# A change to a kernel

A Trainium2 kernel in raw Bass. Each change is traced through the code before it is run; then its result is given, and at the end why.

## The inputs

From the reference program:

~~~python
D_MODEL = 1024
BATCH = 1
SEQ = 1024
DEPTH = 1
DEC_BATCH = 1
DEC_SEQ = 64
PAST_LEN = 512
CHUNK = 64
CONV_W = 4
D_RNN = 1024
RG_BLOCKS = 8
RG_BW = D_RNN // RG_BLOCKS
RG_C = 8.0
D_ML = 2 * D_MODEL
H_ML = 8
DH_IN = D_ML // H_ML
DK = 128
DV = 256
D_FF = 4 * D_MODEL
EPS = 1e-6
IN_SIZES = (D_RNN, D_RNN, D_ML, D_ML, H_ML, H_ML, D_MODEL, D_MODEL)
D_IN_TOTAL = 2 * D_RNN + 2 * D_ML + 2 * H_ML + 2 * D_MODEL
kernel_name = 'hawk_mlstm_parallel_streaming_step'
~~~

The reference program's inputs, by name, type and shape:

~~~text
x_prompt: float32 [1, 1024, 1024]
x_sample: float32 [1, 64, 1024]
state_rglru_conv: float32 [1, 1, 3, 1024]
state_rglru_h: float32 [1, 1, 1024]
state_mlstm_conv: float32 [1, 1, 3, 2048]
state_mlstm_C: float32 [1, 1, 8, 256, 128]
state_mlstm_n: float32 [1, 1, 8, 128]
state_mlstm_m: float32 [1, 1, 8]
norm_mix: float32 [1, 1024]
w_in: float32 [1, 1024, 8208]
b_if: float32 [1, 16]
conv_rglru_w: float32 [1, 4, 1024]
conv_rglru_b: float32 [1, 1024]
rglru_wa: float32 [1, 8, 128, 128]
rglru_ba: float32 [1, 1024]
rglru_wx: float32 [1, 8, 128, 128]
rglru_bx: float32 [1, 1024]
rglru_lambda: float32 [1, 1024]
conv_mlstm_w: float32 [1, 4, 2048]
conv_mlstm_b: float32 [1, 2048]
mlstm_wq: float32 [1, 8, 256, 128]
mlstm_wk: float32 [1, 8, 256, 128]
mlstm_wv: float32 [1, 8, 256, 256]
w_branch_a: float32 [1, 1024, 1024]
w_branch_b: float32 [1, 2048, 1024]
w_out: float32 [1, 1024, 1024]
norm_mlp: float32 [1, 1024]
w_mlp_up: float32 [1, 1024, 4096]
w_mlp_down: float32 [1, 4096, 1024]
norm_final: float32 [1024]
~~~

## The kernel

This version passes the check below. Parts that the changes do not touch are left out, as marked.

~~~python
from contextlib import ExitStack
import numpy as np
import concourse.bass as bass
from concourse import mybir
F32 = mybir.dt.float32
F32R = mybir.dt.float32r
ACT = mybir.ActivationFunctionType
ALU = mybir.AluOpType
P = 128
D_MODEL = 1024
SEQ = 1024
DEC_SEQ = 64
# ... lines 13 to 22 left out
KB = D_MODEL // P
# ... lines 24 to 31 left out
NCH = SEQ // CH + 1
# ... lines 33 to 36 left out
CLEN = [CH] * (NCH - 1) + [DEC_SEQ]
CHUNK = 512
# ... lines 39 to 46 left out
W_HEAD = W_Z0 + 4
PER_HEAD = 10
LAST_HEAD = HEADS - 1
W_GB = W_HEAD + PER_HEAD * LAST_HEAD + 2
GBS = KB - 1
W_OUT = W_GB + 2 * GBS
# ... lines 53 to 57 left out
D_GB = D_HEAD + D_PER_HEAD * HEADS - 4
D_EARLY = D_GB
B_GROUPS = 2
B_UNITS = 4 * B_GROUPS
D_OUT = D_GB + 2 * KB
# ... lines 63 to 72 left out
A_HD, B_HD = A_X0 + 2, B_X0 + 2
A_GB, B_GB = A_HD + 4 * LAST_HEAD + 2, B_HD + 4 * LAST_HEAD + 2
A_WO, B_WO = A_GB + (GBS + 1) // 2, B_GB + GBS // 2
# ... lines 76 to 79 left out
POOL_BLOCKS = (4, 0, 0)
# ... lines 81 to 86 left out
FORMS = 7
B11, T1, T2, B21, T3, B22, T4 = range(FORMS)
P5, P6, P2, P7, P1, P3, P4 = range(1, FORMS + 1)
# ... lines 90 to 92 left out
ALL_GROUPS = UP_GROUPS + DOWN_GROUPS
# ... lines 94 to 96 left out
QUARTERS = 7
# ... lines 98 to 136 left out
XC, R, I, TH, G, SQ, H, GG = range(8)
# ... lines 138 to 144 left out
HB = COLS // 2
HBT = ((0, 274), (274, HB))
B_FIRST, B_SECOND = slice(0, HB), slice(HB, COLS)
# ... lines 148 to 157 left out
def build(nc, x_t, small_d, rowmask_d, w_d, c0_d, rows_d, mixa_d, y_d, conv_d, hlast_d, c_d, n_d, m_d):
# ... lines 159 to 161 left out
    sem = lambda name: outer.enter_context(nc.semaphore(name))
# ... lines 163 to 178 left out
    w_raw = sb("w_raw", [P, 2, CHUNK])
    w_hi = sb("w_hi", [P, 2, CHUNK], F32R)
    w_lo = sb("w_lo", [P, 2, CHUNK], F32R)
# ... lines 182 to 259 left out
        tmp = sb_in(st, "tmp", [P, 4, COLS])
# ... lines 261 to 292 left out
    raw11, raw12, raw21 = w_raw[:, 0, :], w_raw[:, 1, :], rstd[:, 0:CHUNK]
    raw22s = [rstd[:, CHUNK:2 * CHUNK], raw22[:]]
    w_his = [w_hi[:, 0, :], w_hi[:, 1, :], hi2[:], hi3[:]]
    w_los = [w_lo[:, 0, :], w_lo[:, 1, :], lo2[:], lo3[:]]
# ... lines 297 to 299 left out
    res_t = [tmp[:, 0, 0:HALF]] * 3 + [tmp[:, 2, 0:HALF]]
    res_s = [tmp[:, 1, 0:HALF]] * 3 + [stage[:, 0, 0:HALF]]
    last_t3 = stage[:, 2, 0:HALF]
    squares = [tmp[:, 2, 0:MC]] * (KB - 1) + [stage[:, 1, 0:MC]]
    def as2(ap):
        return ap.rearrange("p (a b) -> p a b", a=2)
# ... lines 306 to 311 stand in the diff
    kz = bc[:, 2, :]
    vt3 = vt[:].rearrange("p (c v) -> p c v", v=VW)
    conv1, conv2 = vt[:, 0:COLS], vt[:, COLS:2 * COLS]
    s_small, s_rowmask, s_raw0, s_raw1 = sem("small_in"), sem("rowmask_in"), sem("raw0_in"), sem("raw1_in")
    s_raw = [s_raw0, s_raw1]
    s_x = [sem(f"x_in{j}") for j in range(KB)]
    s_whi, s_wlo = sem("chunk_hi"), sem("chunk_split")
    s_chunk = sem("chunk_multiplied")
    s_drA, s_drB = sem("slot_a_drained"), sem("slot_b_drained")
    s_dr = [s_drA, s_drB]
# ... lines 322 to 325 left out
    s_sq, s_ssum, s_norm, s_std, s_rstd, s_nhi, s_nlo = [sem(n) for n in (
# ... lines 327 to 347 left out
    m_one, m_z, m_oe = sem("ml_v_ones"), sem("ml_z"), sem("ml_o_out")
# ... lines 349 to 363 left out
    w_add, v_hi, v_lo = sem("weights_combined"), sem("weight_form_hi"), sem("weight_form_split")
    s_mm, s_snap, s_q = sem("product_done"), sem("partial_copied"), sem("quarter_out")
# ... lines 366 to 460 left out
    def b_index(t, product):
        q = FORMS * t + product
        if t == B_UNITS - 1 and product in (P3, P4):
            q -= 1
        return q
# ... lines 466 to 469 left out
    def b_weights(q):
        last = (b_index(B_UNITS - 1, P7), b_index(B_UNITS - 1, P3))
# ... lines 472 to 478 left out
    def loop(eng, n, body):
        with eng.Fori(0, n) as i:
            body(i)
    @block.sync
    def _(sp):
        sp.dma_start(w_raw[:, 0, :], w_d[0]).then_inc(s_raw[0], 16)
        sp.dma_start(small[:, S_GAIN:], small_d[:, S_GAIN:]).then_inc(s_x[0], 16)
        for j in range(KB):
            sp.dma_start(acc[:, j, :], x_t[j]).then_inc(s_x[j], 16)
            if j == 0:
                sp.dma_start(w_raw[:, 1, :], w_d[2]).then_inc(s_raw[1], 16)
            elif j == 1:
                sp.wait_ge(s_raw[0], 16)
                sp.dma_start(third_raw[:], w_d[1]).then_inc(s_raw[0], 16)
            elif j == 2:
                sp.wait_ge(s_raw[1], 16)
                sp.dma_start(fourth_raw[:], w_d[3]).then_inc(s_raw[1], 16)
            elif j == 3:
                sp.dma_start(small[:, 0:S_GAIN], small_d[:, 0:S_GAIN]).then_inc(s_small, 16)
        def fetch(j, c, at):
            src = w_d[at:at + 1] if isinstance(at, int) else w_d[bass.ds(sp.snap(at), 1)]
            sp.wait_ge(s_wlo, j - 1)
            sp.dma_start(w_raw[:, c, :], src.rearrange("a p m -> p (a m)")).then_inc(s_raw[c], 16)
# ... lines 502 to 545 left out
        def b_load(f):
            sp.dma_start(b_form[f][1][:].bitcast(F32), y_forms_d[B_AT[f], :, 0:4, :]).then_inc(s_x[f + 1], 16)
# ... lines 548 to 554 left out
        sp.wait_ge(s_chunk, W_GB)
# ... lines 556 to 569 left out
        sp.wait_ge(m_oe, NCH * HEADS)
        gb_fetch(10, 2 * GBS)
        sp.wait_ge(s_wlo, W_GB + 13)
        b_raw(raw11, 0, 0, r_raw11)
        sp.wait_ge(s_chunk, W_GB + 12)
        b_load(B21)
        b_load(T3)
        sp.wait_ge(s_wlo, W_GB + 14)
        b_raw(raw12, 0, 1, r_raw12)
        b_raw(b_raw22[1][:], 1, 3, r_raw22[1])
        sp.wait_ge(s_chunk, W_GB + 14)
        b_load(B22)
        b_load(T4)
        for t in range(1, B_UNITS + 1):
            if t < B_UNITS:
                if t > 1:
                    sp.wait_ge(v_lo, b_index(t - 2, P4) + 1)
                    b_raw(b_raw22[t % 2][:], t, 3, r_raw22[t % 2])
                sp.wait_ge(w_add, 4 * t - 1)
                b_raw(raw11, t, 0, r_raw11)
                sp.wait_ge(v_lo, b_index(t - 1, P7) + 1)
                b_raw(b_raw21[:], t, 2, r_raw21)
                sp.wait_ge(w_add, 4 * t)
                b_raw(raw12, t, 1, r_raw12)
            if t == 1:
                sp.wait_ge(g_st, 16 * KB)
                b_row_load(0)
                sp.wait_ge(ao_st[0], 16 * KB // 2)
                sp.wait_ge(ao_st[1], 16 * KB // 2)
                b_row_load(1)
# ... lines 600 to 613 stand in the diff
        fetch(W_OUT + 2, 0, D_OUT + 1)
        fetch(W_OUT + 3, 1, D_OUT + KB + 1)
        with sp.Fori(1, KB // 2) as j:
            for n in range(2):
                for q in range(2):
                    fetch(4 * j + (W_OUT + 2 * n + q), q, 2 * j + (D_OUT + KB * n + q))
        def late22_11(group, r):
# ... lines 621 to 625 left out
            else:
                sp.wait_ge(v_lo, FORMS * (u - 2) + P4 + 1 + B_PRODUCTS)
            raw(raw22s[r % 2], second + 1, r_raw22[r % 2])
            if start and r == 0:
                sp.wait_ge(s_wlo, W_MLP - 1)
            else:
                sp.wait_ge(w_add, 4 * u - 1 + B_ADDS)
            raw(raw11, first, r_raw11)
        def late21_12(group, r):
            u, start = 4 * group + r, isinstance(group, int) and group == 0
            first, second = weights_at(group, r)
            if not (start and r == 0):
                sp.wait_ge(v_lo, index(group, r, P7) - FORMS + 1 + B_PRODUCTS)
            raw(raw21, second, r_raw21)
            if start and r == 0:
                sp.wait_ge(s_wlo, W_MLP)
            else:
                sp.wait_ge(w_add, 4 * u + B_ADDS)
# ... lines 644 to 651 left out
        def first_weights():
# ... lines 653 to 655 left out
            sp.wait_ge(s_chunk, W_MLP)
            late_forms(0)
            sp.wait_ge(w_add, 3 + B_ADDS)
# ... lines 659 to 663 left out
            sp.wait_ge(v_lo, index(0, 1, P7) - FORMS + 1 + B_PRODUCTS)
            raw(raw21, second, r_raw21)
            late_form(2, 1)
            sp.wait_ge(w_add, 4 + B_ADDS)
# ... lines 668 to 671 left out
        def up_weights(group):
            for r in range(4):
                u = 4 * group + r
                first = 32 * group + (D_MLP + 2 * r)
                sp.wait_ge(v_lo, index(group, r, P4) - 2 * FORMS + 1 + B_PRODUCTS)
                raw(raw22s[r % 2], first + 9, r_raw22[r % 2])
                sp.wait_ge(w_add, 4 * u - 1 + B_ADDS)
                raw(raw11, first, r_raw11)
                sp.wait_ge(v_lo, index(group, r, P7) - FORMS + 1 + B_PRODUCTS)
                raw(raw21, first + 8, r_raw21)
                sp.wait_ge(w_add, 4 * u + B_ADDS)
# ... lines 683 to 710 left out
        for c in range(2 * KB):
            if c < 2:
                sp.wait_ge(w_add, 4 * UNITS - 1 + c + B_ADDS)
            elif c < 4:
                sp.wait_ge(v_lo, index(ALL_GROUPS - 1, 3, P7) + 1 + B_PRODUCTS)
            else:
                sp.wait_ge(s_wlo, W_MLP + c - 3)
# ... lines 718 to 723 left out
        for t, (lo, hi) in enumerate(LAST_TILES[:-1]):
            parts = [(f_yv, slice(POOL_BLOCKS[t], KB))] + ([(f_yp, slice(0, POOL_BLOCKS[t]))] if t == 0 else [])
            for done, js in parts:
                sp.wait_ge(done, t + 1)
                for c0, c1, at in ((lo, min(hi, SEQ), lo), (SEQ, hi, SAMPLE0)):
                    if c0 < c1:
                        sp.dma_start(y_d[js, :, at:at + c1 - c0].rearrange("j p c -> p j c"), acc[:, js, c0:c1])\
                            .then_inc(s_out, 16)
        for piece in (0, 2):
            last_rows(sp, piece)
        sp.wait_ge(s_out, 16 * (4 + TILES + 2 + LAST_PIECES))
        sp.wait_ge(m_cout, 32 * HEADS + 16)
    @block.gpsimd
    def _(pool):
        nc.gpsimd.memset(ones[:], 1.0).then_inc(s_const, 1)
# ... lines 739 to 747 stand in the diff
            nc.gpsimd.tensor_tensor(w_lo[:, c, :], w_raw[:, c, :], w_hi[:, c, :].bitcast(F32),
                                    ALU.subtract).then_inc(s_wlo, 1)
        split(0, 0, True)
        split(1, 0, True)
        pool.wait_ge(s_whi, 3)
        nc.gpsimd.tensor_tensor(third_lo[:], third_raw[:], third_hi[:].bitcast(F32), ALU.subtract).then_inc(s_wlo, 1)
        pool.wait_ge(s_whi, 4)
        nc.gpsimd.tensor_tensor(fourth_lo[:], fourth_raw[:], fourth_hi[:].bitcast(F32), ALU.subtract).then_inc(s_wlo, 1)
        pool.wait_ge(s_ssum, KB - 1)
        pool.wait_ge(s_chunk, 2)
        split(0, 2, True)
        split(1, 2, True)
        def both(i):
            split(0, i + 3, False)
            split(1, i + 3, False)
        loop(pool, W_HEAD // 2 - 3, both)
        def y_sum(h, n):
# ... lines 765 to 770 left out
            elif n > 1:
                pool.wait_ge(t_sum, 4 * h + (1 if n == 2 else 3))
            nc.gpsimd.tensor_tensor(out, x, y, ALU.subtract).then_inc(t_sum, 1)
        def head_chunks(h):
            j = (PER_HEAD // 2) * h + W_HEAD // 2
            for p in range(3):
                split(0, j + p, False)
                split(1, j + p, False)
# ... lines 779 to 788 stand in the diff
            split(0, j, False)
            split(1, j, False)
        def b_weight_lo(q, src):
            s = b_weights(q)
            pool.wait_ge(v_hi, q + 1)
            nc.gpsimd.tensor_tensor(b_los[s], src, b_his[s].bitcast(F32), ALU.subtract).then_inc(v_lo, 1)
        def b_combine(out, x, y, op):
            nc.gpsimd.tensor_tensor(out, x, y, op).then_inc(w_add, 1)
# ... lines 797 to 800 left out
        def b_sum3(t):
            pool.wait_ge(r_raw11, 32 * t + 32)
            pool.wait_ge(w_add, 4 * t + 1)
            b_combine(b_raw21[:], raw11, b_raw21[:], ALU.subtract)
        def b_sum2(t):
            pool.wait_ge(v_lo, b_index(t, P5) + 1)
            b_combine(b_sum[:], b_sum[:], raw11, ALU.subtract)
        def b_sum4(t):
            pool.wait_ge(r_raw12, 32 * t + 32)
            pool.wait_ge(v_lo, b_index(t, P6) + 1)
            b_combine(b_sum[:], raw12, b_sum[:], ALU.subtract)
        def b_next(t):
            b_sum1(t)
            b_sum3(t)
            b_weight_lo(b_index(t, P5), b_sum[:])
            b_sum2(t)
            b_weight_lo(b_index(t, P6), b_sum[:])
            b_weight_lo(b_index(t, P2), raw12)
        b_weight_lo(0, raw11)
        b_next(0)
        for t in range(B_UNITS):
            final = t == B_UNITS - 1
            b_sum4(t)
            b_weight_lo(b_index(t, P7), b_raw21[:])
            if not final:
                b_weight_lo(b_p1(t + 1), raw11)
            b_weight_lo(b_index(t, P3), b_sum[:])
            b_weight_lo(b_index(t, P4), b_raw22[t % 2][:])
# ... lines 829 to 841 stand in the diff
            nc.gpsimd.tensor_tensor(w_los[s], src, w_his[s].bitcast(F32), ALU.subtract).then_inc(v_lo, 1)
        def combine(out, a, b, op):
            nc.gpsimd.tensor_tensor(out, a, b, op).then_inc(w_add, 1)
        def sum1(group, r):
            u = 4 * group + r
            pool.wait_ge(r_raw21, 16 * u + 16 + B_RAWS)
            pool.wait_ge(r_raw22[r % 2], 32 * group + (16 * (r // 2) + 16) + B_RAWS // 2)
            combine(wsum[:], raw21, raw22s[r % 2], ALU.add)
        def sum3(group, r):
            pool.wait_ge(r_raw11, 16 * (4 * group + r) + 16 + B_RAWS)
            pool.wait_ge(w_add, 4 * (4 * group + r) + 1 + B_ADDS)
            combine(raw21, raw11, raw21, ALU.subtract)
        def sum2(group, r):
            pool.wait_ge(v_lo, index(group, r, P5) + 1 + B_PRODUCTS)
            combine(wsum[:], wsum[:], raw11, ALU.subtract)
        def sum4(group, r):
            pool.wait_ge(r_raw12, 16 * (4 * group + r) + 16 + B_RAWS)
            pool.wait_ge(v_lo, index(group, r, P6) + 1 + B_PRODUCTS)
            combine(wsum[:], raw12, wsum[:], ALU.subtract)
        def unit(group, r, final=False):
# ... lines 862 to 867 left out
            if not final:
                pool.wait_ge(v_lo, index(group, r, P3) + 1 + B_PRODUCTS)
# ... lines 870 to 877 left out
        def first_unit():
# ... lines 879 to 884 left out
            pool.wait_ge(v_lo, index(0, 0, P3) + 1 + B_PRODUCTS)
# ... lines 886 to 892 left out
        nc.gpsimd.tensor_tensor(w_los[0], raw11, w_his[0].bitcast(F32), ALU.subtract).then_inc(v_lo, 1)
# ... lines 894 to 896 left out
        pool.wait_ge(s_chunk, W_MLP)
# ... lines 898 to 912 left out
        for c in range(2 * KB):
            hi_c, lo_c = down_weights(c)
            pool.wait_ge(s_whi, W_MLP + c + 1)
            nc.gpsimd.tensor_tensor(lo_c, last_raws[c % 4], hi_c.bitcast(F32), ALU.subtract).then_inc(s_wlo, 1)
# ... lines 917 to 922 left out
    def _(pe):
        def weight_block(slot, k, last_k, chunk, ws, off, last, rhs_hi, rhs_lo, before=None, done=None, parts=None):
            if chunk is not None:
                pe.wait_ge(s_wlo, chunk + 1)
            if before is not None:
                before(k)
            hi, lo = (w[:, off:off + P] for w in parts or (w_hi[:, ws, :], w_lo[:, ws, :]))
            terms = list(enumerate(((hi, rhs_hi), (hi, rhs_lo), (lo, rhs_hi))))
            order = [(n, t) for n in range(3) for t in range(TILES)]
            for n, t in order:
                w, r = terms[n][1]
                mm = nc.tensor.matmul(slots[slot][:, t, :], w, r(k)[:, t * TW:(t + 1) * TW],
                                      start=(k == 0 and n == 0), stop=(k == last_k and n == 2))
            if last:
                mm.then_inc(s_chunk, 1)
            elif k == last_k and done is not None:
                mm.then_inc(done, 1)
        def product(slot, blocks, rhs_hi, rhs_lo, before=None, done=None):
# ... lines 941 to 963 left out
        def first_block():
            hi, lo = w_hi[:, 0, 0:P], w_lo[:, 0, 0:P]
            pe.wait_ge(s_nhi, 1)
            pe.wait_ge(s_wlo, 1)
            for n, (w, x) in enumerate(((hi, u_hi), (lo, u_hi), (hi, u_lo))):
                if n == 2:
                    pe.wait_ge(s_nlo, 1)
# ... lines 971 to 973 left out
        def first_xr(k):
            pe.wait_ge(s_nlo, k + 1)
# ... lines 976 to 993 left out
        def rg(i, first=False):
# ... lines 995 to 1017 left out
        with pe.Fori(1, KB // 2) as i:
            rg(i)
        pe.wait_ge(s_drA, A_G)
        product(0, full(W_EARLY), *U)
        pe.wait_ge(s_drB, B_G)
        product(1, full(W_GATES), *U)
        def ao(i):
            for half in range(2):
                pe.wait_ge(s_dr[half], (A_AO, B_AO)[half] + i)
# ... lines 1027 to 1036 stand in the diff
        pe.wait_ge(w_act, ROWS_ACT)
        for r, row in enumerate((EE, MASK)):
            for c in range(NCH):
                o = (r * NCH + c) * HEADS
                mm = nc.tensor.transpose(ps[:, 6, o:o + HEADS], acc[0:HEADS, row, KEY0[c]:KEY0[c] + CH],
                                         small[0:HEADS, S_ID:S_ID + HEADS])
        mm.then_inc(w_tr, 1)
        pair_of(W_Z0, A_X0 + 1, B_X0 + 1)
        def head(h, final=False):
            c0, a0, b0 = W_HEAD + PER_HEAD * h, A_HD + 4 * h, B_HD + 4 * h
            C = (lambda k: xc_hi[:, k, :], lambda k: xc_lo[:, k, :])
            pe.wait_ge(s_drA, a0)
            product(0, [(c0, 0, 0, False), (None, 0, P, False)], *C,
                    before=lambda k: pe.wait_ge(m_clo, 2 * h + k + 1), done=s_k_mm)
            pe.wait_ge(s_drB, b0)
            product(1, [(None, 0, 2 * P, False), (None, 0, 3 * P, True)], *C)
            pe.wait_ge(s_wlo, c0 + 2)
            pe.wait_ge(s_drA, a0 + 1)
            def scores(c):
                if c == 0:
                    pe.wait_ge(w_colz, 1)
                    pe.wait_ge(s_drB, b0 + 1)
                elif c == 1:
                    pe.wait_ge(s_drA, a0 + 2)
# ... lines 1061 to 1077 left out
            mm.then_inc(s_chunk, 1)
# ... lines 1079 to 1081 left out
            for c in range(NCH):
# ... lines 1083 to 1091 left out
                else:
                    if c == 1:
                        pe.wait_ge(s_drB, b0 + 2)
# ... lines 1095 to 1098 left out
                if c >= 2:
                    pe.wait_ge(m_oe, NCH * h + c - 1)
                state = None if c == 0 else csm if c == NCH - 1 else cst[:, c % 2, :]
                for j in range(2):
                    out = ps[:, 3 + c % 2, j * P:j * P + n]
                    nc.tensor.matmul(out, vt3[:, c, j * P:(j + 1) * P], sw[:, c % 2, 0:n],
                                     start=True, stop=state is None)
                    if state is not None:
                        nc.tensor.matmul(out, state[:, j * P:(j + 1) * P], bc[:, 1, t0:t0 + n],
                                         start=False, stop=True)
                if c:
                    pe.wait_ge(m_z, (NCH - 1) * h + c)
                nc.tensor.matmul(ps[:, 3 + c % 2, 2 * P:2 * P + n], ones[:], (zw if c else sw)[:, c % 2, 0:n],
                                 start=True, stop=True).then_inc(m_o_mm, 1)
# ... lines 1113 to 1121 stand in the diff
        for i in range(GBS - 2):
            pe.wait_ge(s_dr[i % 2], (A_GB, B_GB)[i % 2] + i // 2)
            product(i % 2, full(W_GB + 2 * i), *U)
        for c in range(4):
            i = GBS - 2 + c % 2
            if c < 2:
                pe.wait_ge(s_dr[i % 2], (A_GB, B_GB)[i % 2] + i // 2)
            for k in range(4):
                weight_block(i % 2, 4 * (c // 2) + k, KB - 1, W_GB + 2 * (GBS - 2) + c if k == 0 else None, c % 2, k * P,
                             k == 3, *U)
        def b_multiply(q, f, group):
            s, out = b_weights(q), b_pairs[b_slot(q)]
            pe.wait_ge(v_lo, q + 1)
# ... lines 1135 to 1142 left out
            mm.then_inc(s_mm, 1)
        b_multiply(0, B11, 0)
        pe.wait_ge(s_drA, A_WO)
        for t in range(B_UNITS):
            group, final = t // 4, t == B_UNITS - 1
            if t:
                pe.wait_ge(s_q, QUARTERS * t - 2)
# ... lines 1150 to 1152 left out
            else:
                pe.wait_ge(s_drB, B_WO)
            b_multiply(b_index(t, P6), T2, group)
            if t:
                pe.wait_ge(s_q, QUARTERS * t - 1)
            b_multiply(b_index(t, P2), B21, group)
            if t:
                pe.wait_ge(s_q, QUARTERS * t)
            else:
                pe.wait_ge(s_snap, 1)
            b_multiply(b_index(t, P7), T3, group)
            pe.wait_ge(s_q, QUARTERS * t + 2)
            if not final:
                b_multiply(b_p1(t + 1), B11, (t + 1) // 4)
            b_multiply(b_index(t, P3), B22, group)
            pe.wait_ge(s_q, QUARTERS * t + 3)
# ... lines 1169 to 1183 stand in the diff
                product(half, full(W_OUT + 4 * i + 2 * half), *A)
        def multiply(group, r, product, ready):
            s, f, out = slot_of(group, r, product), OPERAND[product], bank(group, r, product)
            pe.wait_ge(v_lo, index(group, r, product) + 1 + B_PRODUCTS)
            for k in range(4):
                if ready is not None:
# ... lines 1190 to 1196 left out
            mm.then_inc(s_mm, 1)
# ... lines 1198 to 1207 left out
        def unit(group, r, ready, ready_next, final=False):
            u = 4 * group + r
            start = isinstance(group, int) and group == 0
            if not (start and r == 0):
                pe.wait_ge(s_q, QUARTERS * u - 2 + B_QUARTERS)
            multiply(group, r, P5, ready)
            if not (start and r == 0):
                pe.wait_ge(s_snap, u + 1 + B_UNITS)
            multiply(group, r, P6, ready)
            if not (start and r == 0):
                pe.wait_ge(s_q, QUARTERS * u - 1 + B_QUARTERS)
            multiply(group, r, P2, ready)
            if start and r == 0:
                pe.wait_ge(s_snap, 1 + B_UNITS)
            else:
                pe.wait_ge(s_q, QUARTERS * u + B_QUARTERS)
            multiply(group, r, P7, ready)
            pe.wait_ge(s_q, QUARTERS * u + 2 + B_QUARTERS)
            if not final:
                multiply(group, r, P1, ready_next)
            if start and r in (1, 2):
                pe.wait_ge(s_q, QUARTERS * u + 3 + B_QUARTERS)
                mean_square(group, r)
            multiply(group, r, P3, ready)
            pe.wait_ge(s_q, QUARTERS * u + 3 + B_QUARTERS)
# ... lines 1233 to 1245 left out
        def group_of(group, first, following_first=None, final=False):
            for r in range(4):
                unit(group, r, first if r == 0 else None, following_first if r == 3 else None,
                     final=final and r == 3)
        pe.wait_ge(s_drA, A_ML)
        pe.wait_ge(v_lo, 1 + B_PRODUCTS)
        for k in range(4):
            pe.wait_ge(s_nlo, LO_AT[0, B11, k])
# ... lines 1254 to 1258 left out
        mm.then_inc(s_mm, 1)
# ... lines 1260 to 1280 left out
        for n in range(LAST_BANKS):
            if n % 2 == 0:
                pe.wait_ge(s_q, QUARTERS * (UNITS - 1) + (3, 5)[n // 2] + B_QUARTERS)
            for k in range(KB):
                if n == 0:
                    pe.wait_ge(s_nhi, HI_LAST + k + 1)
                if k % 4 == 0:
                    pe.wait_ge(s_whi, W_MLP + 2 * n + k // 4 + 1)
                last_term(n, k, 0, k == 0, False)
        for n in range(LAST_BANKS):
            for k in range(KB):
                if k % 4 == 0:
                    pe.wait_ge(s_wlo, W_MLP + 2 * n + k // 4 + 1)
                last_term(n, k, 1, False, False)
        for k in range(0, KB, 2):
            pe.wait_ge(s_nlo, LO_LAST + k + 2)
# ... lines 1297 to 1301 left out
        for q in range(LAST_BANKS, KB * TILES):
            t, n = q // KB, q % KB
            pe.wait_ge(f_prod, q - LAST_BANKS + 1)
            for k in range(KB):
                if t == 0 and k % 4 == 0:
                    pe.wait_ge(s_wlo, W_MLP + 2 * n + k // 4 + 1)
# ... lines 1308 to 1320 left out
    def _(act):
        def a(out, in_, f, inc, **kw):
            nc.scalar.activation(out, in_, f, **kw).then_inc(inc, 1)
# ... lines 1324 to 1328 left out
        for j in range(KB):
# ... lines 1330 to 1334 left out
            if j in (2, 3):
                act.wait_ge(s_raw[j - 2], 32)
# ... lines 1337 to 1418 left out
        for half in range(2):
            ga_load(half, half)
        def ao(i, half, last=False):
# ... lines 1422 to 1469 left out
        for half in range(2):
# ... lines 1471 to 1476 left out
        def head(h, last):
            c0 = W_HEAD + PER_HEAD * h
# ... lines 1479 to 1500 left out
            nc.scalar.activation(vt3[:, 0:6, 0:DV], some_v(0, 6), ACT.Copy).then_inc(s_drA, 1)
            act.wait_ge(s_va, 2 * h + 2)
            nc.scalar.activation(vt3[:, 6:7, 0:DV], some_v(3, 1), ACT.Copy).then_inc(m_vt6, 1)
            act.wait_ge(s_chunk, c0 + 2)
            nc.scalar.activation(vt3[:, 7:NCH, 0:DV], some_v(4, NCH - 7), ACT.Copy).then_inc(s_drB, 1)
# ... lines 1506 to 1538 left out
        def gb_out(i):
            act.wait_ge(s_dr[i % 2], (A_GB, B_GB)[i % 2] + i // 2 + 1)
# ... lines 1541 to 1546 left out
        def b_load(f):
            act.dma_start(b_form[f][1][:].bitcast(F32), y_forms_d[B_AT[f], :, 4:8, :]).then_inc(s_x[f + 1], 16)
        def b_weight_hi(q, src):
            if q >= 4:
                act.wait_ge(s_mm, q - 3)
# ... lines 1552 to 1566 left out
        act.wait_ge(w_add, 1)
        act.wait_ge(s_chunk, W_GB + 13)
# ... lines 1569 to 1571 left out
        act.wait_ge(w_add, 3)
        act.wait_ge(s_chunk, W_GB + 14)
# ... lines 1574 to 1578 left out
        def b_copy1(t):
            act.wait_ge(s_mm, b_p1(t) + 1)
            if t > 4:
                act.wait_ge(b_acc, 4 * (t - 5) + 2)
            elif t:
                act.wait_ge(s_q, QUARTERS * (t - 1) + 3)
            a(b_snap1[:], b_pairs[b_slot(b_p1(t))], ACT.Copy, s_snap)
        def mix_hi(n):
            act.wait_ge(f_row, 2 * n + 2)
            a(act_hi[:, n, :], acc[:, n, :], ACT.Copy, s_nhi)
        def b_step(t, step):
            if (t, step) == (0, 1):
                b_form_hi(0, B22)
            elif (t, step) == (0, 2):
                b_form_hi(0, T4)
            elif (t, step) == (2, 5):
                act.wait_ge(y_st, 32 * HEADS)
                act.wait_ge(t_st, 16 * HEADS)
                b_load(B11)
            elif t == 3 and step in (1, 2, 3):
                if step == 1:
                    b_form_hi(1, B11)
                act.wait_ge(s_mm, b_index(3, (P5, P6, P2)[step - 1]) + 1)
                b_load((T1, T2, B21)[step - 1])
                if step == 3:
                    b_form_hi(1, T1)
            elif (t, step) == (3, 4):
                act.wait_ge(s_mm, b_index(3, P7) + 1)
                b_load(T3)
                b_form_hi(1, T2)
            elif (t, step) == (3, 5):
                b_form_hi(1, B21)
            elif (t, step) == (3, 6):
                act.wait_ge(s_mm, b_index(3, P3) + 1)
                b_load(B22)
                b_form_hi(1, T3)
            elif (t, step) == (4, 0):
                act.wait_ge(s_mm, b_index(3, P4) + 1)
                b_load(T4)
            elif (t, step) == (4, 1):
                b_form_hi(1, B22)
            elif (t, step) == (4, 2):
                b_form_hi(1, T4)
        b_copy1(0)
        for t in range(B_UNITS):
            final = t == B_UNITS - 1
            act.wait_ge(w_add, 4 * t + 2)
# ... lines 1626 to 1630 left out
            b_step(t, 1)
            act.wait_ge(w_add, 4 * t + 4)
            b_weight_hi(b_index(t, P3), b_sum[:])
            b_step(t, 2)
            act.wait_ge(r_raw22[t % 2], 32 * (t // 2) + 32)
            b_weight_hi(b_index(t, P4), b_raw22[t % 2][:])
            b_step(t, 3)
            if not final:
                act.wait_ge(w_add, 4 * t + 5)
                b_weight_hi(b_index(t + 1, P5), b_sum[:])
                b_step(t, 4)
                b_copy1(t + 1)
                act.wait_ge(w_add, 4 * t + 7)
                b_weight_hi(b_index(t + 1, P6), b_sum[:])
                b_step(t, 5)
# ... lines 1646 to 1652 stand in the diff
            load(x_t, ROWS[half], tmp[:, half, :], g_in[half])
        def half_hi(f, j, src, n):
            a(form[f][0][:, j, :], src, ACT.Copy, s_nhi, scale=gain2(n))
        def w_form(group, r, product, src):
            q, s = index(group, r, product), slot_of(group, r, product)
            act.wait_ge(s_mm, q - WSLOTS + 1 + B_PRODUCTS)
            a(w_his[s], src, ACT.Copy, v_hi)
# ... lines 1660 to 1665 left out
        def upper(j):
            p, n = 2 * j, j
            act.wait_ge(s_dr[0], A_WO + j + 1)
# ... lines 1669 to 1678 left out
        def lower_hi(j):
            n = 4 + j
            act.wait_ge(s_dr[1], B_WO + j + 1)
# ... lines 1682 to 1684 left out
        def lower(j):
# ... lines 1686 to 1695 left out
            act.wait_ge(s_nlo, LO_AT[0, T2, j])
# ... lines 1697 to 1717 left out
        act.wait_ge(s_chunk, W_MLP - 1)
        a(w_his[0], raw11, ACT.Copy, v_hi)
        act.wait_ge(w_add, 1 + B_ADDS)
        act.wait_ge(s_chunk, W_MLP)
        a(w_his[1], wsum[:], ACT.Copy, v_hi)
        lower_hi(3)
        act.wait_ge(w_add, 3 + B_ADDS)
# ... lines 1725 to 1730 left out
        act.wait_ge(w_add, 2 + B_ADDS)
# ... lines 1732 to 1734 left out
        act.wait_ge(s_mm, 1 + B_PRODUCTS)
# ... lines 1736 to 1753 left out
        def relu2(group, r, i):
            u, ap = 4 * group + r, hid_out(group, r)[(0, 3)[i]]
            act.wait_ge(s_q, QUARTERS * u + (3, 4)[i] + B_QUARTERS)
# ... lines 1757 to 1797 left out
        def last_weight(c):
            if c in (0, 1, 6):
                act.wait_ge(s_mm, index(ALL_GROUPS - 1, 3, {0: P2, 1: P7, 6: P3}[c]) + 1 + B_PRODUCTS)
            elif c == 10:
                act.wait_ge(s_mm, PRODUCTS + B_PRODUCTS)
# ... lines 1803 to 1956 left out
        def final(t, n):
# ... lines 1958 to 1979 left out
    def _(dve):
# ... lines 1981 to 2190 left out
        def xm(h, chunk, drained, between=lambda step: None, first=False):
# ... lines 2192 to 2231 left out
        def z_out(h, chunk):
            for cb in range(2):
                dve.wait_ge(s_chunk, chunk + 2 * cb + 2)
# ... lines 2235 to 2242 left out
        def head(h, last):
            c0, a0, b0 = W_HEAD + PER_HEAD * h, A_HD + 4 * h, B_HD + 4 * h
# ... lines 2245 to 2257 left out
            dve.wait_ge(s_drB, b0 + 1)
# ... lines 2259 to 2269 left out
            for c in range(NCH):
# ... lines 2271 to 2283 left out
                if c + 1 < NCH:
                    t1, n1 = COL0[c + 1], CLEN[c + 1]
# ... lines 2286 to 2300 left out
            dve.wait_ge(m_oe, NCH * (h + 1))
# ... lines 2302 to 2320 left out
        def gb_out(i):
            dve.wait_ge(s_chunk, W_GB + 2 * i + 2 + (i == GBS - 2))
# ... lines 2323 to 2345 left out
        def b_quarter(t, product, out, part, count):
            q = b_index(t, product)
            dve.wait_ge(s_mm, q + 1)
            dve.wait_ge(s_q, QUARTERS * t + count)
            tt(out, b_pairs[b_slot(q)], part, ALU.add, s_q)
        def b_added(t, part, n, half, count, done):
            dve.wait_ge(s_q, QUARTERS * t + count)
            tt(acc[:, n, half], acc[:, n, half], part, ALU.add, b_acc)
            dve.wait_ge(b_acc, 4 * (t - 4) + done)
        def mix_row(n):
            for k in (2 * n, 2 * n + 1):
                buf, done, count = b_row_buf(k)
                dve.wait_ge(done, count)
                if k:
                    dve.wait_ge(f_row, k)
                tt(acc[:, n, :], acc[:, n, :], buf, (ALU.mult, ALU.add)[k % 2], f_row)
        def mix_lo(n):
            dve.wait_ge(s_nhi, KB + n + 1)
            tt(act_lo[:, n, :], acc[:, n, :], act_hi[:, n, :].bitcast(F32), ALU.subtract, s_nlo)
        def b_step(t, step):
            made = {(0, 1): (B22,), (0, 2): (T4,), (3, 1): (B11,), (3, 3): (T1, T2), (3, 4): (B21,), (3, 5): (T3,),
                    (4, 1): (B22,), (4, 2): (T4,)}
            for f in made.get((t, step), ()):
# ... lines 2369 to 2375 stand in the diff
            b_quarter_part = (b_index(t, P6), b_index(t, P5))
            dve.wait_ge(s_mm, b_quarter_part[0] + 1)
            dve.wait_ge(s_snap, t + 1)
            if t:
                dve.wait_ge(s_q, QUARTERS * t)
            tt(s2, b_pairs[b_slot(b_quarter_part[0])], s1, ALU.add, s_q)
            dve.wait_ge(s_mm, b_quarter_part[1] + 1)
            dve.wait_ge(s_q, QUARTERS * t + 1)
            tt(b_snap4, b_pairs[b_slot(b_quarter_part[1])], s2, ALU.add, s_q)
            b_step(t, 1)
            if t < 4:
                if t == 0:
                    dve.wait_ge(g_st, 16 * KB)
                b_quarter(t, P2, acc[:, n0, B_FIRST], s1, 2)
                b_step(t, 2)
                b_quarter(t, P7, acc[:, n1, B_SECOND], b_snap4, 2)
                b_quarter(t, P7, s2, s2, 1)
                b_step(t, 3)
                b_quarter(t, P3, acc[:, n0, B_SECOND], b_snap4, 2)
                b_step(t, 4)
# ... lines 2396 to 2424 stand in the diff
        def lo_scaled(f, j, src, n):
            dve.wait_ge(s_nhi, HI_AT[0, f, j])
            stt(form[f][1][:, j, :], src, gain2(n), form[f][0][:, j, :].bitcast(F32), ALU.mult, ALU.subtract, s_nlo)
        def lo_plain(f, j, src):
            dve.wait_ge(s_nhi, HI_AT[0, f, j])
            tt(form[f][1][:, j, :], src, form[f][0][:, j, :].bitcast(F32), ALU.subtract, s_nlo)
# ... lines 2431 to 2438 left out
        def res_out(p):
            n, half = ROWS[p], p % 2
            dve.wait_ge(s_chunk, W_OUT + 2 * p + 2 + (p == 0))
# ... lines 2442 to 2447 left out
            dve.wait_ge(s_dr[half], (A_WO, B_WO)[half] + p // 2 + 1)
# ... lines 2449 to 2494 left out
        def mm_done(group, r, product):
            dve.wait_ge(s_mm, index(group, r, product) + 1 + B_PRODUCTS)
        def partials(group, r):
            u = 4 * group + r
            mm_done(group, r, P6)
            dve.wait_ge(s_snap, u + 1 + B_UNITS)
            tt(as2(snap2[:]), bank(group, r, P6), as2(snap1[:]), ALU.add, s_q)
            mm_done(group, r, P5)
            dve.wait_ge(s_q, QUARTERS * u + 1 + B_QUARTERS)
            tt(as2(snap4), bank(group, r, P5), as2(snap2[:]), ALU.add, s_q)
        def quarter(group, r, product, out, part, count):
            mm_done(group, r, product)
            dve.wait_ge(s_q, QUARTERS * (4 * group + r) + count + B_QUARTERS)
# ... lines 2508 to 2510 left out
        def relu2(group, r, i):
            u, ap = 4 * group + r, hid_out(group, r)[(1, 2)[i]]
            dve.wait_ge(s_q, QUARTERS * u + (6, 7)[i] + B_QUARTERS)
# ... lines 2514 to 2543 left out
        def up_unit(group, r, prev, extra=None):
# ... lines 2545 to 2548 left out
            dve.wait_ge(s_q, QUARTERS * (4 * group + r) + B_QUARTERS)
# ... lines 2550 to 2666 left out
        for group in range(UP_GROUPS + 1, ALL_GROUPS):
            for r in range(4):
                u, part1, part2 = 4 * group + r, snap1[:], snap2[:]
                final = (group, r) == (ALL_GROUPS - 1, 3)
# ... lines 2671 to 2855 left out
~~~

## The check

Each version is built for the chip and then run in the instruction-level simulator with its race detector on. The run must end, and the outputs must be finite and agree with the reference within bounds. A version can fail by a data race, a semaphore race, a deadlock, NaN or inf, wrong values, a read of memory that it has not written, or a refusal by the build. The simulator fills memory that was never written with NaN and refuses most reads of bytes that still belong to an earlier tile. The race detector takes semaphore waits and drains, with what follows from them, as order. Queue order serves between TensorE's matmuls and transposes, except in the row-tile case below; on another engine it does not order a compute instruction's write after an earlier compute instruction's read, whatever the distance. It also counts as data races, when nothing orders them, two engines on one PSUM bank and 32-partition quadrant, reads included; two matmuls from different row tiles of one tiling mode into one bank and quadrant; and two Pool instructions in which different Q7 cores both read or both write the same 16 partitions, the cores being counted from each operand's start partition. A wait on an engine's compute instruction covers its earlier compute instructions. Most reads of SBUF or PSUM bytes last written under another tensor's name are refused, padding included.

## Change 1, to the kernel above

~~~diff
--- before.py
+++ after.py
@@ -306,6 +306,10 @@
     b_form = {B11: b_high[0], T1: b_high[1], T2: b_high[2], B21: b_low[0], B22: b_low[1], T3: b_low[2], T4: b_low[3]}
     b_his = [w_hi[:, 0, :], w_hi[:, 1, :], b_hi2[:], b_hi3[:], b_hi4[:], b_hi5[:]]
     b_los = [w_lo[:, 0, :], w_lo[:, 1, :], b_lo2[:], b_lo3[:], b_lo4[:], b_lo5[:]]
+    out_his, out_los = ([w[:, c, :] for c in range(2)] for w in (w_hi, w_lo))
+    out_spare = b_form[T3][0][:].rearrange("p a b -> p (a b)")
+    out_his += [out_spare[:, j * CHUNK:(j + 1) * CHUNK] for j in range(2)]
+    out_los += [out_spare[:, j * CHUNK:(j + 1) * CHUNK] for j in range(2, 4)]
     b_pairs = [ps[:].rearrange("p a b -> p (a b)")[:, 1024 * j + 238:1024 * j + 238 + HB] for j in range(4)]
     b_snap4 = small[:, 0:HB]
     y_quarters = z_rows.rearrange("p a (b c) -> p (a b) c", b=2)
@@ -600,14 +604,15 @@
                 b_row_load(2)
             if t > 5:
                 n = t - 6
+                if t == B_UNITS:
+                    sp.wait_ge(w_add, 4 * B_UNITS - 1)
+                    fetch(W_OUT, 0, D_OUT)
+                    sp.wait_ge(w_add, 4 * B_UNITS)
+                    sp.wait_ge(v_lo, b_index(B_UNITS - 1, P2) + 1)
+                    fetch(W_OUT + 1, 1, D_OUT + KB)
                 for k in range(4 * n + 3, min(4 * n + 7, 12)):
                     sp.wait_ge(f_row, k - 2)
                     b_row_load(k)
-        sp.wait_ge(w_add, 4 * B_UNITS - 1)
-        fetch(W_OUT, 0, D_OUT)
-        sp.wait_ge(w_add, 4 * B_UNITS)
-        sp.wait_ge(v_lo, b_index(B_UNITS - 1, P2) + 1)
-        fetch(W_OUT + 1, 1, D_OUT + KB)
         sp.wait_ge(s_mm, b_index(B_UNITS - 1, P2) + 1)
         for k in range(12, 16):
             b_row_load(k)
@@ -739,9 +744,11 @@
         nc.gpsimd.memset(eps_c[:], EPS).then_inc(s_const, 1)
         one = ones[:, 0:1].broadcast_to([P, CHUNK])
         pool.wait_ge(s_const, 1)
-        def split(c, j, first):
+        def split(c, j, first, free=None):
             pool.wait_ge(s_raw[c], 16 * j + 16)
-            if not first:
+            if free is not None:
+                pool.wait_ge(s_chunk, free)
+            elif not first:
                 pool.wait_ge(s_chunk, 2 * j + c - 1)
             nc.gpsimd.tensor_tensor(w_hi[:, c, :], w_raw[:, c, :], one, ALU.mult).then_inc(s_whi, 1)
             pool.wait_ge(s_whi, 2 * j + c + 1)
@@ -779,10 +786,10 @@
             y_sum(h, 0)
             split(0, j + 3, False)
             y_sum(h, 1)
+            split(1, j + 3, False)
             y_sum(h, 2)
-            split(1, j + 3, False)
+            split(0, j + 4, False)
             y_sum(h, 3)
-            split(0, j + 4, False)
             split(1, j + 4, False)
         loop(pool, HEADS, head_chunks)
         for j in range(W_GB // 2 + 4, W_OUT // 2):
@@ -829,13 +836,15 @@
             if not final:
                 pool.wait_ge(v_lo, b_index(t, P3) + 1)
                 b_next(t + 1)
+        for c in range(4):
+            pool.wait_ge(s_whi, W_OUT + c + 1)
+            nc.gpsimd.tensor_tensor(out_los[c], w_raw[:, c % 2, :], out_his[c].bitcast(F32), ALU.subtract)\
+                .then_inc(s_wlo, 1)
         for c in range(2):
-            pool.wait_ge(s_mm, (b_index(B_UNITS - 2, P4), b_index(B_UNITS - 1, P5))[c] + 1)
-            split(c, W_OUT // 2, False)
-        def out_chunks(i):
-            split(0, i + (W_OUT // 2 + 1), False)
-            split(1, i + (W_OUT // 2 + 1), False)
-        loop(pool, KB - 1, out_chunks)
+            split(c, W_OUT // 2 + 2, True, W_OUT + c + 1)
+        with pool.Fori(3, KB) as i:
+            split(0, i + W_OUT // 2, False)
+            split(1, i + W_OUT // 2, False)
         def lo(group, r, product, src):
             q, s = index(group, r, product), slot_of(group, r, product)
             pool.wait_ge(v_hi, q + 1 + B_PRODUCTS)
@@ -1027,10 +1036,12 @@
                 product(half, full(W_WPA + 4 * i + 2 * half), lambda k: ya_hi[:, k, :], lambda k: ya_lo[:, k, :],
                         before=lambda k: pe.wait_ge(r_ylo, k + 1 + FREE))
         loop(pe, KB // 2, ao)
-        def pair_of(chunk, a, b):
+        def pair_of(chunk, a, b, out=None):
             pe.wait_ge(s_drA, a)
             product(0, full(chunk), *U)
             pe.wait_ge(s_drB, b)
+            if out is not None:
+                pe.wait_ge(m_oe, out)
             product(1, full(chunk + 2), *U)
         pair_of(W_X0, A_X0, B_X0)
         pe.wait_ge(w_dve, ROWS_DVE)
@@ -1113,9 +1124,10 @@
                 if c + 2 < NCH:
                     scores(c + 2)
             pe.wait_ge(m_c, NCH * h + NCH)
-            pe.wait_ge(m_oe, NCH * h + NCH)
-            if not final:
-                pair_of(c0 + 2, a0 + 2, b0 + 2)
+            if final:
+                pe.wait_ge(m_oe, NCH * h + NCH)
+            else:
+                pair_of(c0 + 2, a0 + 2, b0 + 2, NCH * h + NCH)
                 pair_of(c0 + 6, a0 + 3, b0 + 3)
         loop(pe, LAST_HEAD, head)
         head(LAST_HEAD, True)
@@ -1169,15 +1181,15 @@
             b_multiply(b_index(t, P4), T4, group)
         A = (lambda k: act_hi[:, k, :], lambda k: act_lo[:, k, :])
         pe.wait_ge(s_q, QUARTERS * B_UNITS - 1)
-        for c in range(4):
-            half = c % 2
-            if c < 2:
-                pe.wait_ge(s_dr[half], (A_WO, B_WO)[half])
-            if c == 1:
-                pe.wait_ge(s_q, QUARTERS * B_UNITS)
-            for k in range(4):
-                weight_block(half, 4 * (c // 2) + k, KB - 1, W_OUT + c if k == 0 else None, half, k * P, k == 3, *A,
-                             before=lambda k: pe.wait_ge(s_nlo, KB + k + 1))
+        for k in range(KB):
+            for half in range(2):
+                c = 2 * (k // 4) + half
+                if k == 0:
+                    pe.wait_ge(s_dr[half], (A_WO, B_WO)[half])
+                    if half:
+                        pe.wait_ge(s_q, QUARTERS * B_UNITS)
+                weight_block(half, k, KB - 1, W_OUT + c if k % 4 == 0 else None, half, (k % 4) * P, k % 4 == 3, *A,
+                             before=lambda k: pe.wait_ge(s_nlo, KB + k + 1), parts=(out_his[c], out_los[c]))
         with pe.Fori(1, KB // 2) as i:
             for half in range(2):
                 pe.wait_ge(s_dr[half], (A_WO, B_WO)[half] + i)
@@ -1646,7 +1658,21 @@
                 act.wait_ge(r_raw12, 32 * t + 64)
                 b_weight_hi(b_index(t + 1, P2), raw12)
                 b_step(t, 6)
-        for n in range(KB):
+        def out_hi(c):
+            act.wait_ge(s_raw[c % 2], 16 * (W_OUT // 2 + c // 2) + 16)
+            last = B_UNITS - 1
+            act.wait_ge(s_mm, (b_index(last - 1, P4), b_index(last, P5), b_index(last, P7), b_index(last, P7))[c] + 1)
+            a(out_his[c], w_raw[:, c % 2, :], ACT.Copy, s_whi)
+        out_hi(0)
+        mix_hi(0)
+        mix_hi(1)
+        out_hi(1)
+        mix_hi(2)
+        mix_hi(3)
+        mix_hi(4)
+        out_hi(2)
+        out_hi(3)
+        for n in range(5, KB):
             mix_hi(n)
         act.wait_ge(s_nlo, KB + KB)
         for half in range(2):
@@ -2369,7 +2395,8 @@
                 b_form_lo(int(t > 0), f)
             if t >= 5 and step == 1:
                 mix_row(2 * (t - 5))
-                mix_row(2 * (t - 5) + 1)
+                if t < B_UNITS - 1:
+                    mix_row(2 * (t - 5) + 1)
         s1, s2 = b_snap1[:], b_snap2[:]
         for t in range(B_UNITS):
             n0, n1 = 2 * (t % 4), 2 * (t % 4) + 1
@@ -2396,29 +2423,31 @@
                 b_quarter(t, P4, acc[:, n1, B_FIRST], s2, 5)
                 b_step(t, 5)
             else:
+                final = t == B_UNITS - 1
                 b_quarter(t, P2, s1, s1, 2)
+                b_step(t, 2)
                 b_added(t, s1, n0, B_FIRST, 3, 1)
-                b_step(t, 2)
+                if final:
+                    mix_lo(0)
                 b_quarter(t, P7, s1, b_snap4, 2)
                 b_quarter(t, P7, s2, s2, 1)
-                b_added(t, s1, n1, B_SECOND, 4, 2)
-                b_step(t, 3)
-                if t == B_UNITS - 1:
-                    for n in range(4):
+                if not final:
+                    b_added(t, s1, n1, B_SECOND, 4, 2)
+                b_quarter(t, P3, b_snap4, b_snap4, 2)
+                if final:
+                    b_added(t, s1, n1, B_SECOND, 4, 2)
+                    b_quarter(t, P4, s2, s2, 5)
+                    for n in range(1, 5):
                         mix_lo(n)
-                b_quarter(t, P3, b_snap4, b_snap4, 2)
+                    mix_row(5)
+                    mix_lo(5)
                 b_added(t, b_snap4, n0, B_SECOND, 6, 3)
-                b_step(t, 4)
-                if t == B_UNITS - 1:
-                    mix_lo(4)
-                    mix_lo(5)
-                    mix_row(6)
-                b_quarter(t, P4, s2, s2, 5)
+                if not final:
+                    b_quarter(t, P4, s2, s2, 5)
                 b_added(t, s2, n1, B_FIRST, 7, 4)
-                b_step(t, 5)
-        mix_row(7)
-        mix_lo(6)
-        mix_lo(7)
+        for n in (6, 7):
+            mix_row(n)
+            mix_lo(n)
         dve.wait_ge(m_cout, 32 * HEADS + 16)
         V.memset(tmp[:, 3, :], 0.0).then_inc(s_zero, 1)
         dve.wait_ge(s_zero, 1)
~~~

### Trace

1. The hunks in order.
 - Names: `out_his`/`out_los`; chunks 0 and 1 are the `w_hi`/`w_lo` halves, chunks 2 and 3 are four 512-column pieces of `b_form[T3][0]`.
 - SP: the fetches of W_OUT and W_OUT+1 move into the `t == B_UNITS` pass, ahead of row load 11.
 - Pool `split` gains `free`, a wait on `s_chunk`.
 - Pool `head_chunks`: splits and `y_sum` are reordered.
 - Pool: lo parts of four output chunks, then two splits with `free`, then Fori(3, KB).
 - PE `pair_of`: the `m_oe` wait moves between the two products.
 - PE: the first output pair is interleaved by k over PSUM slots 0 and 1.
 - ACT: `out_hi` increments `s_whi`, mixed with `mix_hi`.
 - DVE: `mix_row(5)` moves late, and the last unit's quarters, `b_added` and `mix_lo` are reordered (`s_q`, `b_acc`, `f_row`, `s_nlo`; buffers `s1`, `s2`, `b_snap4`, `acc`).

2. Space and operands. The spare needs 4 × 512 = 2048 columns. A form holds four blocks of HB, and HB exceeds 274 by its second tile, about 544, so about 2176 columns; it fits. It is an hi operand already fed to TensorE, and its writers ACT and Pool may write SBUF. The last reader of T3 is product P7 of unit 7, index 7·7+4 = 53. `out_hi(2)` and `out_hi(3)` wait for `s_mm` ≥ 54, which closes reads by PE. Whether a later MLP form shares those bytes is in lines left out.

3. Weight slots for chunks 0 and 1. `out_hi(0)` waits for `b_index(6,P4)+1` = 50 and `out_hi(1)` for 51, the same values the removed Pool splits used for the same `w_hi` halves. Pool's lo write follows `s_whi` ≥ W_OUT+c+1, hence follows the same s_mm wait. The lo halves are thus free too.

4. Can `s_whi` be met by mixed increments? ACT adds W_OUT+1 to W_OUT+4 in order. Pool's next increment comes in `split(0, W_OUT//2+2, ...)`, after Pool has waited for W_OUT+4. Its own wait is 2j+c+1 = W_OUT+5, exact. Pool's earlier increments precede ACT's: ACT waits for `s_raw` of a fetch that SP issues after `s_wlo` ≥ W_OUT-1 and `w_add` ≥ 31, both late on Pool. Ordered.

5. Raw buffers. `fetch(W_OUT+2, 0)` waits for `s_wlo` ≥ W_OUT+1, after Pool's lo of chunk 0, which itself followed ACT's read. `fetch(W_OUT+3, 1)` waits W_OUT+2. `fetch(W_OUT+4, 0)` waits W_OUT+3, the lo of chunk 2. The first split writes `w_hi[:,0]` after `s_chunk` ≥ W_OUT+1; the new PE order finishes chunks 0, 1 at k=3 and 2, 3 at k=7, so the count names chunk 0. In the Fori, i=3 makes chunks W_OUT+6, +7 behind `s_chunk` ≥ W_OUT+5, +6; i=7 makes +14, +15. All 16 chunks are covered.

6. Does SP stall the row stream? At t=8, SP waits for `w_add` 31, 32 and `v_lo` 53 before row 11. Row 11 serves only `mix_row(5)`, now after P4's quarter. Rows 8 and 9 for `mix_row(4)` go in pass t=7, with row 10 waiting for `f_row` ≥ 8, given by DVE at t=6. `mix_lo(0)` needs `mix_hi(0)`, which follows `out_hi(0)`; that needs the fetch of W_OUT and `s_mm` 50. ACT's own P4 hi needs `s_mm` 52; PE reaches it on `s_q` 47. No cycle.

7. Head hunks. Product 0 of `pair_of` uses slot 0, while the outputs being drained by `m_oe` sit in banks `3 + c % 2`; the wait still precedes product 1. With three tiles per slot, banks 0 to 2 and 3 to 5 are separate. Pool's `split(1, j+3)` waits for `s_chunk` 2(j+3), which is c0+6, reached after product 1 of `pair_of(c0 + 2, ...)` and product 0's chunks; some waits of `y_sum` are left out, so only the printed ones can be traced.

8. DVE, last unit t=7. `s_q` starts at 49; `s2` makes 50, `b_snap4` 51. The order is then:
 - `b_quarter(t, P2, s1, s1, 2)` makes 52.
 - `b_added(s1, n0, ..., 3, 1)` waits for 52 and then `b_acc` ≥ 4·3+1 = 13, so its read of `s1` is closed before `s1` is rewritten.
 - `b_quarter(t, P7, s1, b_snap4, 2)` reads `b_snap4`, makes 53.
 - `b_quarter(t, P7, s2, s2, 1)` waits for 50, makes 54.
 - `b_quarter(t, P3, b_snap4, b_snap4, 2)` waits for `s_mm` ≥ 55 and `s_q` ≥ 51, and writes `b_snap4`.

9. Is the write of `b_snap4` ordered after the P7 read of it? In units 4 to 6, `b_added(t, s1, n1, B_SECOND, 4, 2)` stands between and waits for `s_q` ≥ 7t+4, which is the P7 increment. In unit 7 that call now comes after the P3 quarter. The P3 quarter's own wait of 51 is satisfied by the write of `b_snap4`, before the P7 read.

10. Could `s_mm` ≥ 55 carry the order? PE before P3 of unit 7 waits for `s_q` ≥ 49+2 = 51 and `v_lo` ≥ 55. Pool's lo for P3 waits on `v_hi`; ACT's hi for index 54 waits for `s_mm` ≥ 51 and `w_add` 32. None of these needs `s_q` 53. PE's wait for 52 stands only before P4, and it is below 53 too. The P7 quarter's read and the P3 quarter's write of `small[:, 0:HB]` are therefore unordered. Queue order on VectorE does not count for a write after an earlier read; the Trainium skill's VectorE page says the drain between ops is a start gap and not a visibility fence.

11. The remaining DVE lines: the P4 quarter waits for 49+5 = 54, covering both P7 quarters; `b_added(b_snap4, ..., 6, 3)` waits for 55; rows 5 to 7 follow `f_row` counts. `mix_lo(0)` through `mix_lo(5)` wait for their `s_nhi`. These close.

12. Weighing: the values would come out right and no cycle appears in the printed waits, but the unordered read and write of `b_snap4` in unit 7 is present on every schedule, since the program has no wait that covers it. The forecast is a data race reported between the P7 and P3 quarters on DVE.

Verdict before the run: it fails with a data race (chance of passing: 5 in 100).

### Result

The version passed the check. It also gave the right result on a Trainium2 chip.

## Why change 1 passed

A near version failed with a data race:

~~~text
RaceCondition: Single-core race (core 0)
WRITE(tmp) without proper synchronization with prior op READ(b_lo5) which is PE instruction #8164, but this WRITE is only synchronized with PE instructions through #8074. The current op is SDMA packets on HWDGE queue of Activation (qActDynamicHW) engines 0,1,2,3,4,5,6,7,8,9,10,11,12,13,14,15 (#109 on engine 0).
Prior Instruction I-6856 :  PE Matmult out=[dt.float32@ps_set+2560:[[4096, 128], [1, 364]]] in=[dt.float32r@act_hi_set+5096:[[8736, 128], [1, 364]], dt.float32r@b_lo5_set:[[512, 128], [1, 128]]] start_tensor_calc=False stop_tensor_calc=False tile_size=(128, 128) tile_position=(0, 0) 
[cut]
~~~

From that version to this one:

~~~diff
--- before.py
+++ after.py
@@ -307,5 +307,8 @@
     b_his = [w_hi[:, 0, :], w_hi[:, 1, :], b_hi2[:], b_hi3[:], b_hi4[:], b_hi5[:]]
     b_los = [w_lo[:, 0, :], w_lo[:, 1, :], b_lo2[:], b_lo3[:], b_lo4[:], b_lo5[:]]
-    out_his, out_los = ([w[j] for j in (0, 1, 4, 5)] for w in (b_his, b_los))
+    out_his, out_los = ([w[:, c, :] for c in range(2)] for w in (w_hi, w_lo))
+    out_spare = b_form[T3][0][:].rearrange("p a b -> p (a b)")
+    out_his += [out_spare[:, j * CHUNK:(j + 1) * CHUNK] for j in range(2)]
+    out_los += [out_spare[:, j * CHUNK:(j + 1) * CHUNK] for j in range(2, 4)]
     b_pairs = [ps[:].rearrange("p a b -> p (a b)")[:, 1024 * j + 238:1024 * j + 238 + HB] for j in range(4)]
     b_snap4 = small[:, 0:HB]
@@ -1659,5 +1662,5 @@
             act.wait_ge(s_raw[c % 2], 16 * (W_OUT // 2 + c // 2) + 16)
             last = B_UNITS - 1
-            act.wait_ge(s_mm, (b_index(last - 1, P4), b_index(last, P5), b_index(last, P7), b_index(last, P3))[c] + 1)
+            act.wait_ge(s_mm, (b_index(last - 1, P4), b_index(last, P5), b_index(last, P7), b_index(last, P7))[c] + 1)
             a(out_his[c], w_raw[:, c % 2, :], ACT.Copy, s_whi)
         out_hi(0)
~~~

The exposed place is where output chunks 2 and 3 wait for PE. After the mixing steps ACT issues `load(x_t, ROWS[half], tmp[:, half, :], g_in[half])`. The wait printed above it is `act.wait_ge(s_nlo, KB + KB)`, which counts DVE's lo parts and says nothing of PE's output matmuls.

In the near version `out_los` took `w[j] for j in (0, 1, 4, 5)`, so chunk 3's lo part lay in `b_lo5`. The message names PE reading `b_lo5` against an ACT-queue DMA writing `tmp`. Since it reports those as one conflict, they share bytes. The operand `act_hi_set+5096` is 4 × 1092 + 728, thus k = 4, t = 2, and `ps_set+2560` is bank 5: chunk 3, slot 1.

Now `out_los += [out_spare[:, j * CHUNK:(j + 1) * CHUNK] for j in range(2, 4)]` puts that part in T3's form. With a row of 1092 columns, HB is 546 and the form holds 2184, enough for 2048. The last T3 product is index 53, and ACT waits for `b_index(last, P7)` + 1 = 54 before writing there. The run reports no conflict over the new place. The rule, that this DMA's write needs a wait covering PE's earlier read, comes from the check and the message.

The trace in hindsight. Step 12 went wrong in its forecast that a data race would be reported between the two accesses. Step 9 and the counts stand: P7's first quarter reads `b_snap4` and makes `s_q` 53, while `b_quarter(t, P3, b_snap4, b_snap4, 2)` waits for 51, and no printed wait covers 53. Yet the run reported no race. Step 12 took this as certain on every schedule and said that the program has no such wait, although parts of `b_multiply` and of ACT's `b_weight_hi`, on which step 10's chain rests, are left out. The P3 quarter also reads `b_snap4` itself and overwrites the same range in place. Whether a wait that is not printed or the checker's treatment of this form explains the pass is not shown; no message says so.

Step 10 also leaned on the VectorE page's drain warning. That passage measures stale reads after a write, not a write after a read, so it did not support the claim.

Step 2 left the real risk half visited. It checked T3's earlier readers and size but never set the new buffers against the `tmp` load, whose printed wait names only `s_nlo`.

To carry over. When weights are parked in borrowed buffers, check both the last old reader before the new write and the next DMA into shared bytes after the new reads. Where parts of the waiting chain are left out, a wait missing from the printed lines supports a likely race, not a certain one.
